# A change to a kernel

A Trainium2 kernel in raw Bass. Each change is traced through the code before it is run; then its result is given, and at the end why.

## The inputs

From the reference program:

~~~python
D_MODEL = 2048
BATCH = 1
SEQ = 512
DEPTH = 1
SB_HEADS = 8
SB_HEAD_DIM = 128
SB_WIDTH = SB_HEADS * SB_HEAD_DIM
SB_BLOCK = 128
HG_HEADS = 8
HG_KEY_DIM = 128
HG_VAL_DIM = 128
HG_K_WIDTH = HG_HEADS * HG_KEY_DIM
HG_V_WIDTH = HG_HEADS * HG_VAL_DIM
HG_CHUNK = 64
IN_COLS = 3 * SB_WIDTH + 2 * HG_K_WIDTH + 2 * HG_V_WIDTH + 2 * D_MODEL
D_FF = 5632
CONV_WIDTH = 3
EPS = 1e-6
kernel_name = "hybrid_stickbreaking_hgrn2_convffn"
_drawn_inputs = setup_inputs
def setup_inputs(seed: int = 0) -> dict:
    key = jax.random.key(seed)
    ks = jax.random.split(key, 16)
    f32 = jnp.float32
    nrm = lambda k, shape, s: jax.random.normal(k, shape, f32) * s
    return {
        "x": nrm(ks[0], (BATCH, SEQ, D_MODEL), 1.0),
        "g_mix": 1.0 + nrm(ks[1], (DEPTH, D_MODEL), 0.02),
        "w_in": nrm(ks[2], (DEPTH, D_MODEL, IN_COLS), D_MODEL ** -0.5),
        "g_q": 1.0 + nrm(ks[3], (DEPTH, SB_HEAD_DIM), 0.02),
        "g_k": 1.0 + nrm(ks[4], (DEPTH, SB_HEAD_DIM), 0.02),
        "lb_logits": nrm(ks[5], (DEPTH + 1, HG_K_WIDTH), 0.5),
        "g_hg_out": 1.0 + nrm(ks[6], (DEPTH, HG_VAL_DIM), 0.02),
        "p_a": nrm(ks[7], (DEPTH, SB_WIDTH, D_MODEL), SB_WIDTH ** -0.5),
        "p_b": nrm(ks[8], (DEPTH, HG_V_WIDTH, D_MODEL), HG_V_WIDTH ** -0.5),
        "w_o": nrm(ks[9], (DEPTH, D_MODEL, D_MODEL), D_MODEL ** -0.5),
        "g_ffn": 1.0 + nrm(ks[10], (DEPTH, D_MODEL), 0.02),
        "w_up": nrm(ks[11], (DEPTH, D_MODEL, 2 * D_FF), D_MODEL ** -0.5),
        "conv_w": nrm(ks[12], (DEPTH, CONV_WIDTH, 2 * D_FF), CONV_WIDTH ** -0.5),
        "conv_b": nrm(ks[13], (DEPTH, 2 * D_FF), 0.02),
        "w_down": nrm(ks[14], (DEPTH, D_FF, D_MODEL), D_FF ** -0.5),
    }
def setup_inputs(seed=0):
    import zlib
    import numpy as np
    out = dict(_drawn_inputs(seed))
    spreads = {}
    factors = {'g_mix': 4.102,
     'g_q': 28.393,
     'g_k': 26.674,
     'lb_logits': 2.908,
     'g_hg_out': 8.0,
     'g_ffn': 13.263,
     'conv_b': 13.085}
    for name, (base, spread) in spreads.items():
        noise = np.random.default_rng([zlib.crc32(name.encode()), seed]).standard_normal(out[name].shape)
        drawn = base * np.exp(spread * noise) if base else spread * noise
        out[name] = __import__('jax').numpy.asarray(drawn.astype(out[name].dtype))
    for name, factor in factors.items():
        out[name] = (out[name] * factor).astype(out[name].dtype)
    return out
~~~

## The kernel

This version passes the check below. Parts that the changes do not touch are left out, as marked.

~~~python
import numpy as np
import concourse.bass as bass
from concourse import mybir
F32 = mybir.dt.float32
F32R = mybir.dt.float32r
I32 = mybir.dt.int32
ALU = mybir.AluOpType
ACT = mybir.ActivationFunctionType
P = 128
SEQ = 512
DM = 2048
KT = DM // P
HEADS = 8
FF = 5632
FT = FF // P
# ... lines 16 to 22 left out
NB = SEQ // P
# ... lines 24 to 31 left out
GROUP = 4
# ... lines 33 to 35 left out
HALF = SEQ // 2
KP = KT // 2
CYCLE = KP + GROUP
RING = 6
SC = 4 * P
# ... lines 41 to 46 stand in the diff
        d += 1
        return (c, d - 1, GROUPS_F[g], True, True)
    slots, d = [], 0
    for f in range(FT):
# ... lines 51 to 64 left out
TABLE = feed_forward_slots()
SLOTS = len(TABLE)
# ... lines 67 to 73 left out
DOWNS = sorted((d, c) for t in TABLE if t[0] == "down" for c, d, _, _, last in t[1] if last)
# ... lines 75 to 83 left out
ROW = [0, 512, 896, 1152, 1280]
P_MIX, P_FFN, P_CONV = 0, KT, 2 * KT
P_LB0 = P_CONV + 2 * FT * 4
P_LB1 = P_LB0 + HEADS
P_GQ = P_LB1 + HEADS
# ... lines 89 to 95 stand in the diff
    def did(self, ins):
        ins.then_inc(self.sem, 1)
        self.n += 1
    def wait(self, back=0):
        self.eng.wait_ge(self.sem, self.base + (self.n - back))
def build_program(nc, x_t, wstream, wslots, wfirst, params, out_t):
# ... lines 102 to 104 left out
    T = SEQ * 4
    def sb(name, cols, at, dt=F32):
        return nc.alloc_sbuf_tensor_at(name, [P, cols], dt, offset=base + at)
# ... lines 108 to 111 left out
    R2 = R1 + 2 * KT * T
# ... lines 113 to 120 left out
    y_raw = sb("y_raw", KT * SEQ, R2)
    y_lo = sb("y_lo", KT * SEQ, R2, F32R)
    x_sq = sb("x_sq", KT * SEQ, R3)
    y_hi = sb("y_hi", KT * SEQ, R3, F32R)
    NZ = ROW[4]
    za = sb("za", NZ, R3)
    sp = sb("sp", NZ, R3 + 4 * NZ)
    sp_lo = sb("sp_lo", NZ, R3 + 4 * NZ, F32R)
# ... lines 129 to 134 stand in the diff
    pre = sb("pre", SEQ, at + NB * T + 4 * 6 * P + T)
    suf = sb("suf", SEQ, at + NB * T + 4 * 6 * P + 2 * T)
    assert at + NB * T + 4 * 6 * P + 3 * T <= R4
    tile = [R4 + j * T for j in range(12)]
    qn, kn, v_in, v_tok = (sb(n, SEQ, tile[j]) for j, n in enumerate(("qn", "kn", "v_in", "v_tok")))
    sq, ms, rs, tmp, r_tok, og = (sb(n, SEQ, tile[4 + j]) for j, n in
                                  enumerate(("sq", "ms", "rs", "tmp", "r_tok", "og")))
# ... lines 142 to 145 left out
    xr = [sb(f"xr{j}", SEQ, tile[j]) for j in range(2)]
    hb = [sb(f"hb{j}", SEQ, tile[10 + j]) for j in range(2)]
    c0 = R4 + 12 * T
    ident = sb("ident", P, c0)
# ... lines 150 to 156 stand in the diff
    K = 1024
    ring_at = [0, 7 * K, 14 * K, 21 * K, R1 + 46 * K, R1 + 53 * K]
    w4_raw = [sb(f"w4_raw{j}", WC, a) for j, a in enumerate(ring_at)]
    w4_lo = [sb(f"w4_lo{j}", WC, a, F32R) for j, a in enumerate(ring_at)]
    w4_hi = [sb(f"w4_hi{j}", WC, a + 4 * WC, F32R) for j, a in enumerate(ring_at)]
    VC = 7 * HALF
    kp_at = [R2 + 8 * VC * j for j in range(4)] + [32 * K, R1, R1 + 32 * K, R1 + 14 * K]
# ... lines 164 to 170 left out
    s_at = [R1 + 28 * K, R1 + 60 * K, R4 - 4 * T, R4 - 2 * T] + [R4 + 2 * T * j for j in range(4)]
    s_hi = [sb(f"s_hi{j}", SEQ, a, F32R) for j, a in enumerate(s_at)]
    s_raw = [sb(f"s_raw{j}", SEQ, a + T) for j, a in enumerate(s_at)]
    s_lo = [sb(f"s_lo{j}", SEQ, a + T, F32R) for j, a in enumerate(s_at)]
    PAD = 2
    a_pad = [sb("a_gate", SEQ + PAD, tile[8]), sb("a_val", SEQ + PAD, tile[8] + T + 32)]
    y_gate, y_val = sb("y_gate", SEQ, tile[10] + 64), sb("y_val", SEQ, tile[11] + 64)
# ... lines 178 to 183 stand in the diff
    ones = sb("ones", P, c0)
    c0 += 4 * P
    par = sb("par", NPAR, c0)
    c0 = (c0 + 4 * NPAR + 31) // 32 * 32
    lb = sb("lb", 4 * HEADS, c0)
    c0 += 16 * HEADS
    gq_s = sb("gq_s", 1, c0)
    wait_cell = sb("wait_cell", 1, c0 + 32)
# ... lines 192 to 194 left out
    ntri, nones, nmask = (sb(n, P, tile[j]) for j, n in enumerate(("ntri", "nones", "nmask")))
    bank = [nc.alloc_psum_tensor(f"bank{j}", [P, SEQ], F32) for j in range(8)]
    Z = bank[2:6]
    misc_a, misc_b = bank[6], bank[7]
    BANKS2, BANKS3 = [2, 3, 4, 5], [6, 7]
    sem = nc.alloc_semaphore
    w_in_slot = [sem(f"w_in_slot{j}") for j in range(WSLOTS)]
    w_hi_ready, w_ready = sem("w_hi_ready"), sem("w_ready")
    unit_done = sem("unit_done")
    tile_out = sem("tile_out")
    par_in = sem("par_in")
    x_arrived = [sem(f"x_arrived{j}") for j in range(8)]
    const_step, const_ready = sem("const_step"), sem("const_ready")
    u_hi_ready, u_ready, x_sq_ready = sem("u_hi_ready"), sem("u_ready"), sem("x_sq_ready")
    sumsq_ready, rms_sum, rms_ms, rms_rs, rms_step = (
        sem(n) for n in ("sumsq_ready", "rms_sum", "rms_ms", "rms_rs", "rms_step"))
    lb_exp, lb_max = sem("lb_exp"), sem("lb_max")
# ... lines 212 to 224 stand in the diff
    gate_in = [sem(f"gate_in{j}") for j in range(2)]
    gate_sig, m_raw_ready, m_hi_ready, m_ready = (
        sem("gate_sig"), sem("m_raw_ready"), sem("m_hi_ready"), sem("m_ready"))
    xr_in = [sem(f"xr_in{j}") for j in range(2)]
    h_stored = [sem(f"h_stored{j}") for j in range(2)]
    h_sq_ready, v_raw_ready, t_step, t_ready, v_hi_ready, v_ready = (
        sem("h_sq_ready"), sem("v_raw_ready"), sem("t_step"), sem("t_ready"), sem("v_hi_ready"), sem("v_ready"))
    w4_in = [sem(f"w4_in{j}") for j in range(RING)]
    w4_step, w4_sums, w4_hi_ready, w4_ready, slot_done = (
        sem("w4_step"), sem("w4_sums"), sem("w4_hi_ready"), sem("w4_ready"), sem("slot_done"))
    p1_ready, up_out, first_out, a_ready, dve4_step = (
        sem("p1_ready"), sem("up_out"), sem("first_out"), sem("a_ready"), sem("dve4_step"))
    pad_ready, conv_start, conv_ready, silu_ready = (
        sem("pad_ready"), sem("conv_start"), sem("conv_ready"), sem("silu_ready"))
    s_raw_ready, s_hi_ready, s_ready = sem("s_raw_ready"), sem("s_hi_ready"), sem("s_ready")
# ... lines 240 to 245 stand in the diff
    def col(t, j):
        return t[:, bass.ds(j, 1)] if not isinstance(j, int) else t[:, j:j + 1]
    def place(n):
        if isinstance(n, int):
            return n, n % RING, n // RING + 1
        i, c = n
        at_ = LOOP0 + c
# ... lines 253 to 267 left out
    def stage_of(d):
        if d < END:
            return stage[d % STAGES], added[d % STAGES], 16 * (d // STAGES + 1)
        j = (d - END) % END_STAGES
        return stage_end[j], added[STAGES + j], 16 * ((d - END) // END_STAGES + 1)
# ... lines 273 to 282 left out
    LEVEL_AT = {0: (0, 0), 1: (0, 256), 2: (1, 0), 3: (1, 256), 4: (0, 0), 5: (0, 256), 6: (1, 0)}
    ROUND = [(0, 1, 2, 3), (4, 5, 6)]
    with nc.Block() as block:
        @block.sync
        def _(sp_):
# ... lines 288 to 291 left out
            def load_slot(n, ring):
                sp_.dma_start(w4_raw[ring][:, 0:SC], wslots[n, :, :]
                              if isinstance(n, int) else wslots[bass.ds(n, 1), :, :]
                              .rearrange("o p c -> (o p) c")).then_inc(w4_in[ring], 16)
            XC = KT * SEQ // 8
            sp_.dma_start(par[:, :], params).then_inc(par_in, 16)
            load_unit(0, 0)
            for e in range(8):
                sp_.dma_start(x_in[:, e * XC:(e + 1) * XC], x_t[:, e * XC:(e + 1) * XC]).then_inc(x_arrived[e], 16)
                if e == 2:
                    load_unit(1, 1)
            load_unit(2, 2)
            load_unit(3, 3)
            with sp_.Fori(1, START4 // WSLOTS) as r:
                for slot in range(WSLOTS):
                    sp_.wait_ge(unit_done, r * WSLOTS + (slot + 1))
                    load_unit(r * WSLOTS + slot, slot)
            sp_.wait_ge(sums_step[3], 16 * NPRE)
            for n in range(NPRE):
                if n < RING:
                    sp_.wait_ge(unit_done, WSLOTS + START4 - WSLOTS + min(n, WSLOTS - 1) + 1)
                else:
                    sp_.wait_ge(slot_done, n - RING + 1)
                sp_.dma_start(w4_raw[n % RING][:, :], sums_dram[n, :, :]).then_inc(w4_in[n % RING], 16)
            with sp_.Fori(NPRE // RING, SLOTS // RING) as r:
# ... lines 317 to 322 stand in the diff
            def step(ins):
                nonlocal n
                ins.then_inc(const_step, 1)
                n += 1
# ... lines 327 to 345 left out
            def first_sums(stage_, batch):
                if stage_ > 0:
                    pool.wait_ge(sums_step[stage_ - 1], 16 * BATCH * (batch + 1))
                for n in range(batch * BATCH, (batch + 1) * BATCH):
                    def at_(j, k=1):
# ... lines 351 to 353 left out
                    if stage_ == 1:
                        pool.dma_start(at_(S1, 2), at_(A22, 2), accum_op=ALU.add).then_inc(sums_step[1], 16)
                    if stage_ == 2:
                        pool.dma_start(at_(S2), at_(S1), accum_op=ALU.add).then_inc(sums_step[2], 16)
                    if stage_ == 3:
                        pool.dma_start(at_(S4), at_(S2), accum_op=ALU.add).then_inc(sums_step[3], 16)
# ... lines 360 to 383 left out
            with pool.Fori(0, KT // 2 - 1) as r:
                for j in range(2):
                    pool.wait_ge(tile_out, r * 2 + (2 + TILES3 + j + 1))
                    pool.dma_start(cols(out_t, r * 2 + j), hb[j][:, :]).then_inc(h_stored[j], 16)
                    pool.dma_start(xr[j][:, :], cols(x_t, r * 2 + (j + 2))).then_inc(xr_in[j], 16)
            for j in range(2):
                c = KT - 2 + j
                pool.wait_ge(tile_out, 2 + TILES3 + c + 1)
                pool.dma_start(cols(out_t, c), hb[j][:, :]).then_inc(h_stored[j], 16)
            for j in range(2):
# ... lines 394 to 400 stand in the diff
                while seen < (d if d < END else d - END_STAGES + 2):
                    _, done, value = stage_of(seen)
# ... lines 403 to 409 stand in the diff
        def _(act):
            steps = Steps(act, act_step)
            def split_hi(n, slot, arrived):
                act.wait_ge(w_in_slot[slot], arrived)
                act.wait_ge(unit_done, n + 1)
                act.activation(w_hi[slot][:, :], w_raw[slot][:, :], ACT.Copy).then_inc(w_hi_ready, 1)
# ... lines 416 to 450 left out
            def inv_sqrt_start(ready, value, done):
                act.wait_ge(ready, value)
                steps.did(act.activation(rs[:, :], ms[:, :], ACT.Ln))
                steps.wait()
                act.activation(rs[:, :], rs[:, :], ACT.Exp, scale=-0.5).then_inc(done, 1)
            def squares_of(x, hi):
                steps.did(act.activation(sq[:, :], x, ACT.Square))
                steps.wait()
                act.activation(hi[:, :], sq[:, :], ACT.Copy).then_inc(sq_hi_ready, 1)
            def phase1_body(i):
                for hh in range(HEADS_PER_BODY):
                    def per(a, b):
                        return i * (HEADS_PER_BODY * a) + (hh * a + b)
# ... lines 464 to 466 left out
                    for p in range(HEAD_UNITS):
# ... lines 468 to 479 left out
                        if p == (7 if late else 3):
                            tile_ready(1)
                            squares_of(kn[:, :], sq_hi[0])
                        if p == (8 if late else 4):
                            inv_sqrt_start(ms_ready, per(3, 2), rs_ready)
                        if late and p == 9:
# ... lines 486 to 492 stand in the diff
                            steps.wait()
                            steps.did(act.activation(za[:, :], za[:, :], ACT.Exp, scale=-1.0))
                            steps.wait()
                            act.activation(za[:, :], za[:, :], ACT.Ln, bias=1.0).then_inc(log1p_ready, 1)
                        if p == 7 + 3 * late:
                            act.wait_ge(sp_ready, per(1, 1))
                            act.activation(sp_hi[:, :], sp[:, :], ACT.Copy).then_inc(sp_hi_ready, 1)
                        if p == 8 and not late:
                            act.wait_ge(vt_done, per(2, 1))
                            act.activation(v_tok[:, :], misc_b[:, :], ACT.Copy).then_inc(vt_ready, 1)
                        if p == 9 + 3 * late:
                            act.wait_ge(c_done, per(1, 1))
                            for b in range(NB):
                                ins = act.activation(S[:, b * SEQ + b * P:(b + 1) * SEQ], Z[b][:, b * P:SEQ], ACT.Exp)
                            ins.then_inc(prob_ready, 1)
# ... lines 508 to 510 left out
                            act.activation(rs[:, :], qn[:, :], ACT.Sigmoid).then_inc(sig_ready, 1)
                        if p == 10 + 3 * late:
                            act.wait_ge(mix_done, per(2, 1))
                            act.activation(cols(y_raw, per(1, 0)), misc_a[:, :], ACT.Copy).then_inc(act_step, 1)
                            steps.n += 1
# ... lines 516 to 521 stand in the diff
                            act.activation(rs[:, :], og[:, :], ACT.Sigmoid).then_inc(sig_ready, 1)
                        if p == 15 + late:
                            act.wait_ge(lev_done, per(2, 2))
                            act.activation(S[:, P:SEQ], Z[2][:, 0:3 * P], ACT.Copy)
                            act.activation(S[:, SEQ + 2 * P:2 * SEQ], Z[3][:, 0:2 * P], ACT.Copy)
                            act.activation(S[:, 2 * SEQ + 3 * P:3 * SEQ], Z[3][:, 2 * P:3 * P],
                                           ACT.Copy).then_inc(cross_ready, 1)
# ... lines 529 to 542 left out
            for c in range(4):
                if c == 2:
                    act.wait_ge(yb_ready, HEADS)
                if c == 0:
                    steps.wait()
                act.activation(y_hi[:, c * YC:(c + 1) * YC], y_raw[:, c * YC:(c + 1) * YC],
                               ACT.Copy).then_inc(y_hi_ready, 1)
            load_tables(SIGMOID_SET)
            with act.Fori(0, KT // 2) as i:
                for c in range(2):
                    for p in range(2):
# ... lines 554 to 557 left out
                        if p == 1:
                            act.wait_ge(m_raw_ready, i * 2 + (c + 1))
                            act.activation(cols(m_hi, i * 2 + c), cols(m_raw, i * 2 + c),
                                           ACT.Copy).then_inc(m_hi_ready, 1)
            def tile3(c):
# ... lines 563 to 566 left out
                at_ = SEQ * (1 - c % 2)
# ... lines 568 to 570 left out
            def hi_kp(i):
                act.wait_ge(t_ready, i + 1)
                act.activation(v_hi[i][:, 0:3 * HALF], v_raw[i % 3][:, 0:3 * HALF], ACT.Copy)
                act.activation(v_hi[i][:, 3 * HALF:VC], t_raw[:, :], ACT.Copy).then_inc(v_hi_ready, 1)
            def hi_slot(n):
                if exists(n):
                    at_, ring, loads = place(n)
                    if is_up(n) and not summed(n):
                        act.wait_ge(w4_sums, ups_before(n) + 1)
                    else:
                        act.wait_ge(w4_in[ring], loads * 16)
                    width = WC if is_up(n) else SC
                    act.activation(w4_hi[ring][:, 0:width], w4_raw[ring][:, 0:width], ACT.Copy).then_inc(w4_hi_ready, 1)
# ... lines 584 to 610 left out
            def conv_term(n, f, which):
# ... lines 612 to 615 left out
                at_ = fn * 4 + (P_CONV + 4 * FT * which)
# ... lines 617 to 624 left out
            def take_down(n, d, slots_done):
                act.wait_ge(slot_done, slots_done)
                if d < END:
                    act.wait_ge(stage_free, down_of(n, d + 1))
                elif d >= END + END_STAGES:
                    act.wait_ge(stage_free, STAGES + d - END_STAGES + 1)
                act.activation(stage_of(d)[0][:, :], bank[GROUP + d % GROUP][:, :], ACT.Copy).then_inc(down_out, 1)
            act.sem_inc(down_out, GROUP)
            def position(n):
                hi_slot(later(n, 3))
                at_ = n if isinstance(n, int) else LOOP0 + n[1]
# ... lines 636 to 685 left out
                if f == FT - 1:
# ... lines 687 to 690 left out
                        silu(n, f)
                    if q == KP + 2:
                        s_high(n, f)
                    if KP < q <= CYCLE:
# ... lines 695 to 701 stand in the diff
            with act.Fori(0, LOOPS) as i:
                for c in range(BODY):
# ... lines 704 to 710 stand in the diff
            def split_lo(n, slot):
                dve.wait_ge(w_hi_ready, n + 1)
                dve.tensor_tensor(w_lo[slot][:, :], w_raw[slot][:, :], w_hi[slot][:, :].bitcast(F32),
                                  ALU.subtract).then_inc(w_ready, 1)
# ... lines 715 to 727 left out
            steps.wait()
            for j, at_ in enumerate((P_LB0, P_LB1)):
                dve.tensor_tensor(lb[:, (2 + j) * HEADS:(3 + j) * HEADS], par[:, at_:at_ + HEADS],
                                  lb[:, 0:HEADS], ALU.subtract).then_inc(lb_max, 1)
            XC = KT * SEQ // 4
            split_lo(0, 0)
            for k in range(KT):
                dve.wait_ge(u_hi_ready, k + 1)
                dve.scalar_tensor_tensor(out=cols(u_lo, k), in0=cols(x_in, k), scalar=col(par, P_MIX + k),
                                         in1=cols(u_hi, k).bitcast(F32), op0=ALU.mult,
                                         op1=ALU.subtract).then_inc(u_ready, 1)
                if k == 7:
                    split_lo(1, 1)
            split_lo(2, 2)
            dve.wait_ge(const_ready, 1)
            dve.tensor_copy(ident_r[:, :], ident[:, :])
# ... lines 744 to 750 stand in the diff
            dve.wait_ge(x_sq_ready, 4)
            steps.did(dve.tensor_tensor(x_sq[:, 2 * XC:3 * XC], x_sq[:, 2 * XC:3 * XC],
                                        x_sq[:, 3 * XC:4 * XC], ALU.add))
            split_lo(4, 0)
            steps.wait()
            steps.did(dve.tensor_tensor(x_sq[:, 0:XC], x_sq[:, 0:XC], x_sq[:, 2 * XC:3 * XC], ALU.add))
            steps.wait()
            steps.did(dve.tensor_tensor(x_sq[:, 0:XC // 2], x_sq[:, 0:XC // 2], x_sq[:, XC // 2:XC], ALU.add))
            steps.wait()
            dve.tensor_tensor(sq[:, :], x_sq[:, 0:SEQ], x_sq[:, SEQ:2 * SEQ], ALU.add).then_inc(sumsq_ready, 1)
            dve.wait_ge(lb_exp, 1)
            steps.did(dve.tensor_tensor(lb[:, 2 * HEADS:3 * HEADS], lb[:, 0:HEADS], lb[:, HEADS:2 * HEADS], ALU.add))
            steps.wait()
            steps.did(dve.reciprocal(lb[:, 3 * HEADS:4 * HEADS], lb[:, 2 * HEADS:3 * HEADS]))
            steps.wait()
            steps.did(dve.tensor_tensor(lb[:, 0:HEADS], lb[:, 0:HEADS], lb[:, 3 * HEADS:4 * HEADS], ALU.mult))
            steps.wait()
            steps.did(dve.tensor_scalar(lb[:, HEADS:2 * HEADS], lb[:, 0:HEADS], -1.0, 1.0, ALU.mult, ALU.add))
            STEPS0 = steps.n
            def mean_square(psum, width, done):
                dve.tensor_scalar(ms[:, :], psum[:, :], 1.0 / width, EPS, ALU.mult, ALU.add).then_inc(done, 1)
            def newton(st, out):
                st.did(dve.tensor_tensor(tmp[:, :], rs[:, :], rs[:, :], ALU.mult))
                st.wait()
                st.did(dve.tensor_tensor(tmp[:, :], tmp[:, :], ms[:, :], ALU.mult))
                st.wait()
                st.did(dve.tensor_scalar(tmp[:, :], tmp[:, :], -0.5, 1.5, ALU.mult, ALU.add))
                st.wait()
                st.did(dve.tensor_tensor(out, tmp[:, :], rs[:, :], ALU.mult))
                st.wait()
# ... lines 781 to 787 left out
            def level(L):
                m = 1 << L
                X = halves(xl[:, L * SEQ:(L + 1) * SEQ], m)
                F_, G_ = halves(pre, m), halves(suf, m)
                Q, K = halves(qn, m), halves(kn, m)
# ... lines 793 to 805 stand in the diff
            def select(rnd):
                for L in ROUND[rnd]:
                    m, g = 1 << L, 64 >> L
                    zb, at_ = LEVEL_AT[L]
                    mask = lmask[:, L * 64:(L + 1) * 64].rearrange("p (j r) -> p j r", j=g) \
                        .bitcast(I32).unsqueeze(1).broadcast_to((P, NB, g, m))
                    data = Z[zb][:, at_:at_ + 256].rearrange("p (b j r) -> p b j r", b=NB, j=g)
                    ins = dve.copy_predicated(diagonal(m), mask, data)
                    if rnd == 0 or L != ROUND[rnd][-1]:
                        steps.did(ins)
                        steps.wait()
                        dve.memset(wait_cell[:, :], 0.0)
                if rnd == 0:
                    mask = ident[:, :].bitcast(I32).unsqueeze(1).broadcast_to((P, NB, P))
                    ins = dve.copy_predicated(diagonal(0), mask,
                                              Z[2][:, :].rearrange("p (b t) -> p b t", b=NB))
                ins.then_inc(sel_ready, 1)
            def last_gate(i, hh):
# ... lines 824 to 827 left out
                dve.tensor_tensor(g_out[1][:, :], bank[(hh * HEAD_TILES - 1) % 2][:, :], r_tok[:, :],
                                  ALU.mult).then_inc(tile_out, 1)
            def phase1_body(i):
                for hh in range(HEADS_PER_BODY):
                    def per(a, b):
                        return i * (HEADS_PER_BODY * a) + (hh * a + b)
                    def take(t, out):
                        dve.wait_ge(unit_done, per(HEAD_UNITS, WSLOTS + 2 * t + 2))
                        b = t if late and t < 4 else (hh * HEAD_TILES + t) % 2
                        dve.tensor_tensor(out, bank[b][:, :], r_tok[:, :], ALU.mult).then_inc(tile_out, 1)
# ... lines 838 to 842 left out
                    def squares_lo(k):
                        dve.wait_ge(sq_hi_ready, per(3, k))
                        dve.tensor_tensor(sq_lo[:, :], sq[:, :], sq_hi[k == 3][:, :].bitcast(F32),
                                          ALU.subtract).then_inc(sq_ready, 1)
# ... lines 847 to 853 left out
                    for p in range(HEAD_UNITS):
# ... lines 855 to 868 left out
                        if p == 3 and not late:
                            take(1, kn[:, :])
                            squares_lo(2)
                            normed(1, qn[:, :], gq_s[:, :]).then_inc(qk_ready, 1)
                        if p in ((6, 7, 19) if late else (2, 4, 18)):
                            k = {6: 1, 7: 2, 19: 3}[p] if late else {2: 1, 4: 2, 18: 3}[p]
                            if k == 2 and late:
                                squares_lo(2)
                                normed(1, qn[:, :], gq_s[:, :]).then_inc(qk_ready, 1)
                            dve.wait_ge(ssq_done, per(3, k))
                            mean_square(misc_a, P, ms_ready)
                        if late and p == 8:
                            take(3, pre[:, :])
                        if p == (8 if late else 5):
# ... lines 883 to 888 stand in the diff
                            dve.wait_ge(log1p_ready, per(1, 1))
                            for b in range(NB):
                                ins = dve.scalar_tensor_tensor(out=sp[:, ROW[b]:ROW[b + 1]], in0=Z[b][:, b * P:SEQ],
                                                               scalar=0.0, in1=za[:, ROW[b]:ROW[b + 1]],
                                                               op0=ALU.max, op1=ALU.add)
                            ins.then_inc(sp_ready, 1)
                        if p == 8 + 3 * late:
                            dve.wait_ge(sp_hi_ready, per(1, 1))
                            dve.tensor_tensor(sp_lo[:, :], sp[:, :], sp_hi[:, :].bitcast(F32),
                                              ALU.subtract).then_inc(sp_lo_ready, 1)
# ... lines 899 to 901 left out
                        if p == 10 + 2 * late:
                            dve.wait_ge(sig_ready, per(3, 1))
                            steps.did(dve.tensor_scalar(pre[:, :], pre[:, :], col(lb, per(1, HEADS)),
                                                        col(lb, per(1, 0)), ALU.mult, ALU.add))
                            dve.wait_ge(sig_ready, per(3, 2))
                            dve.tensor_tensor(qn[:, :], qn[:, :], rs[:, :], ALU.mult).then_inc(silu_done, 1)
                            steps.wait()
                            steps.did(dve.tensor_scalar(kn[:, :], pre[:, :], -1.0, 1.0, ALU.mult, ALU.add))
                            steps.wait()
# ... lines 911 to 919 stand in the diff
                        if p == 13 + late:
                            take(6, og[:, :])
                            level(4)
                            level(5)
                        if p == 14 + late:
# ... lines 925 to 927 left out
                            dve.tensor_tensor(og[:, :], og[:, :], rs[:, :], ALU.mult).then_inc(silu_done, 1)
# ... lines 929 to 934 left out
                            steps.wait(2)
# ... lines 936 to 939 left out
                            steps.wait()
                            dve.tensor_scalar(cq[:, 2 * P:3 * P], cq[:, 4 * P:5 * P],
                                              pre[:, 2 * P - 1:2 * P], None, ALU.mult).then_inc(xl_ready, 1)
# ... lines 943 to 953 left out
                        if p == 19 + late:
                            yb = cols(y_raw, per(1, HEADS))
                            steps.did(normed(3, yb, col(par, P_GH)))
                            steps.wait()
                            dve.wait_ge(silu_done, per(2, 2))
                            dve.tensor_tensor(yb, yb, og[:, :], ALU.mult).then_inc(yb_ready, 1)
# ... lines 960 to 968 left out
            for c in range(4):
# ... lines 970 to 973 left out
                dve.tensor_tensor(y_lo[:, c * YC:(c + 1) * YC], y_raw[:, c * YC:(c + 1) * YC],
                                  y_hi[:, c * YC:(c + 1) * YC].bitcast(F32), ALU.subtract).then_inc(y_ready, 1)
# ... lines 976 to 997 left out
            def tile3(c):
                j, i = c % 2, c // 2
                done = START3 + 2 * c + 2 if i < KP - 1 else START4 - 1 + j
# ... lines 1001 to 1008 left out
            def part(t, j, n=1):
# ... lines 1010 to 1029 left out
            def sums(n):
                if not exists(n) or not is_up(n) or summed(n):
                    return
                at_, ring, loads = place(n)
# ... lines 1034 to 1044 left out
            def lo_slot(n):
                if exists(n):
                    at_, ring, loads = place(n)
# ... lines 1048 to 1103 left out
            def conv_tap(n, f, which, tap):
                fn = group_of(n, f)
                y, at_ = (y_gate, y_val)[which], fn * 4 + (P_CONV + 4 * FT * which)
# ... lines 1107 to 1111 left out
                ins = dve.scalar_tensor_tensor(out=y[:, :], in0=a_pad[which][:, PAD - 2 + tap:PAD - 2 + tap + SEQ],
# ... lines 1113 to 1130 left out
            def position(n):
                sums(later(n, 3))
                lo_slot(later(n, 2))
                at_ = n if isinstance(n, int) else LOOP0 + n[1]
# ... lines 1135 to 1207 left out
            for n in range(LOOP0):
                position(n)
            with dve.Fori(0, LOOPS) as i:
                for c in range(BODY):
# ... lines 1212 to 1217 stand in the diff
            def three(out, slot, kk, hi, lo, first, last):
                wh = w_hi[slot][:, kk * P:(kk + 1) * P]
                wl = w_lo[slot][:, kk * P:(kk + 1) * P]
                nc.tensor.matmul(out, wh, hi, start=first, stop=False)
                nc.tensor.matmul(out, wh, lo, start=False, stop=False)
                return nc.tensor.matmul(out, wl, hi, start=False, stop=last)
            def unit(n, slot, b, hi, lo, k0, first, last, ready=None, step=None, halfway=None):
                pe.wait_ge(w_ready, n + 1)
                for kk in range(UK):
                    if ready is not None and kk % step == 0:
                        pe.wait_ge(ready, (k0 + kk) // step + 1)
                    ins = three(bank[b][:, :], slot, kk, cols(hi, k0 + kk), cols(lo, k0 + kk),
# ... lines 1230 to 1232 left out
                ins.then_inc(unit_done, 1)
# ... lines 1234 to 1238 left out
            def to_tokens():
                for b in range(NB):
                    ins = nc.tensor.transpose(misc_b[:, b * P:(b + 1) * P], v_in[:, b * P:(b + 1) * P], ident[:, :])
                ins.then_inc(vt_done, 1)
            def mix(out):
                for b in range(NB):
                    ins = nc.tensor.matmul(out[:, b * P:SEQ], v_tok[:, b * P:(b + 1) * P],
                                           S[:, b * SEQ + b * P:(b + 1) * SEQ], start=b == 0, stop=b == NB - 1,
                                           skip_group_check=True)
# ... lines 1248 to 1253 stand in the diff
                        blk = xl[:, L * SEQ + b * P:L * SEQ + (b + 1) * P]
                        right = halves(blk, m, P)[:, :, 1, :]
                        dst = Z[zb][:, at_ + b * 64:at_ + (b + 1) * 64].rearrange("p (j r) -> p j r", r=m)
                        ins = nc.tensor.matmul(dst, blk, right, start=True, stop=True)
                return ins
# ... lines 1259 to 1262 left out
            def phase1_body(i):
                for hh in range(HEADS_PER_BODY):
                    def per(a, b):
                        return i * (HEADS_PER_BODY * a) + (hh * a + b)
                    late = int(isinstance(i, int) and hh == 0)
                    for p in range(HEAD_UNITS):
                        t, half = divmod(p, 2)
                        if half == 0 and not (late and t in (2, 3)):
                            pe.wait_ge(tile_out, per(HEAD_TILES, t + 1))
                        unit(per(HEAD_UNITS, p), (hh * HEAD_UNITS + p) % WSLOTS, t if late and t < 4 else (hh * HEAD_TILES + t) % 2,
                             u_hi, u_lo, UK * half, half == 0, half == 1,
                             u_ready if late and p < 2 else None, 1, sum_x if late and p == 4 else None)
                        if p in ((6, 7, 19) if late else (2, 4, 18)):
                            pe.wait_ge(sq_ready, per(3, {6: 1, 7: 2, 19: 3}[p] if late else {2: 1, 4: 2, 18: 3}[p]))
                            sum_split_squares(sq_hi[p >= 18]).then_inc(ssq_done, 1)
                        if p == 6 + 3 * late:
                            if late:
# ... lines 1280 to 1289 stand in the diff
                            to_tokens()
                        if p == 9 + 3 * late:
                            pe.wait_ge(sp_lo_ready, per(1, 1))
                            for b in range(NB):
                                for b2 in range(b, NB):
                                    for part in (sp_hi, sp_lo):
                                        ins = nc.tensor.matmul(Z[b][:, b2 * P:SEQ],
# ... lines 1297 to 1299 left out
                            ins.then_inc(c_done, 1)
                        if p == 10 + 3 * late:
                            pe.wait_ge(prob_ready, per(1, 1))
                            pe.wait_ge(vt_ready, per(2, 1))
                            mix(misc_a)
                        if p == 12 + late:
                            pe.wait_ge(tile_out, per(HEAD_TILES, 2 + 5 + 1))
# ... lines 1307 to 1315 stand in the diff
                            pe.wait_ge(sel_ready, per(2, 1))
                            nc.tensor.matmul(Z[2][:, 0:3 * P], kc[:, 0:P], cq[:, 0:3 * P], start=True, stop=True)
                            nc.tensor.matmul(Z[3][:, 0:2 * P], kc[:, P:2 * P], cq[:, 3 * P:5 * P], start=True, stop=True)
                            nc.tensor.matmul(Z[3][:, 2 * P:3 * P], kc[:, 2 * P:3 * P], cq[:, 5 * P:6 * P],
# ... lines 1320 to 1335 left out
            def unit3(i, p, c, half):
                if half == 0:
                    pe.wait_ge(tile_out, i * 2 + (TILES3 + c + 1))
                pe.wait_ge(m_ready, UK * (half + 1))
# ... lines 1340 to 1345 left out
            def up_slot(n):
                _, f, kp = entry(n)
                at_, ring, loads = place(n)
# ... lines 1349 to 1354 left out
                pe.wait_ge(w4_ready, at_ + 1)
                for w, x, b, half in PRODUCTS:
                    out = bank[4 * (f == 1) + b][:, half * HALF:(half + 1) * HALF]
                    wh, wl = (t[ring][:, w * P:(w + 1) * P] for t in (w4_hi, w4_lo))
                    xh, xl_ = (t[kp][:, x * HALF:(x + 1) * HALF] for t in (v_hi, v_lo))
                    nc.tensor.matmul(out, wh, xh, start=kp == 0 and half == 0, stop=False, skip_group_check=True)
# ... lines 1361 to 1366 stand in the diff
                pe.wait_ge(first_out, 1)
                pe.wait_ge(w4_ready, at_ + 1)
# ... lines 1369 to 1374 stand in the diff
                        sh, sl = s_hi[f % 8][:, :], s_lo[f % 8][:, :]
                        nc.tensor.matmul(out, wh, sh, start=first and f == fs[0], stop=False)
                        nc.tensor.matmul(out, wh, sl, start=False, stop=False)
                        ins = nc.tensor.matmul(out, wl, sh, start=False, stop=last and f == fs[-1])
                        kk += 1
                ins.then_inc(slot_done, 1)
            def slot4(n):
# ... lines 1382 to 1385 left out
                if isinstance(n, int) and n == 3:
                    pe.wait_ge(tile_out, 2 + TILES3 + KT)
                    pe.wait_ge(sumsq_ready, 2)
                    sum_squares(bank[7], tmp[:, :]).then_inc(rms_sum, 1)
# ... lines 1390 to 1450 left out
    out = nc.dram_tensor("out_t", (P, KT * SEQ), F32, kind="ExternalOutput").ap()
# ... lines 1452 to 1454 left out
~~~

## The check

Each version is built for the chip and then run in the instruction-level simulator with its race detector on. The run must end, and the outputs must be finite and agree with the reference within bounds. A version can fail by a data race, a semaphore race, a deadlock, NaN or inf, wrong values, a read of memory that it has not written, or a refusal by the build. The simulator fills memory that was never written with NaN and refuses most reads of bytes that still belong to an earlier tile. The race detector takes semaphore waits and drains, with what follows from them, as order. Queue order serves between TensorE's matmuls and transposes, except in the row-tile case below; on another engine it does not order a compute instruction's write after an earlier compute instruction's read, whatever the distance. It also counts as data races, when nothing orders them, two engines on one PSUM bank and 32-partition quadrant, reads included; two matmuls from different row tiles of one tiling mode into one bank and quadrant; and two Pool instructions in which different Q7 cores both read or both write the same 16 partitions, the cores being counted from each operand's start partition. A wait on an engine's compute instruction covers its earlier compute instructions. Most reads of SBUF or PSUM bytes last written under another tensor's name are refused, padding included.

## Change 1, to the kernel above

~~~diff
--- before.py
+++ after.py
@@ -41,6 +41,7 @@
 WC = 7 * P
 GROUPS_F = [[0, 1]] + [list(range(4 * g + 2, 4 * g + 6)) for g in range(10)] + [[FT - 2, FT - 1]]
 STAGES, END_STAGES, END = 2, 8, 168
+LAST = 2
 def feed_forward_slots():
     def whole(c, g):
         nonlocal d
@@ -89,7 +90,7 @@
 P_GK, P_GH = P_GQ + 1, P_GQ + 2
 NPAR = P_GQ + 3
 EXP_LN_SET, SIGMOID_SET = 6, 2
-DVE_STEPS1, ACT_STEPS1 = 110, 18
+DVE_STEPS1, ACT_STEPS1 = 108, 18
 class Steps:
     def __init__(self, eng, sem):
         self.eng, self.sem, self.base, self.n = eng, sem, 0, 0
@@ -129,6 +130,9 @@
     sp_hi = sb("sp_hi", NZ, R3 + 8 * NZ, F32R)
     xl = sb("xl", LEVELS * SEQ, R3)
     at = R3 + 12 * NZ
+    NP = SEQ + SEQ // 2
+    prod, prod_lo = sb("prod", NP, 32 * 1024), sb("prod_lo", NP, 32 * 1024, F32R)
+    prod_hi = sb("prod_hi", NP, 32 * 1024 + 4 * NP, F32R)
     S = sb("S", NB * SEQ, at)
     cq = sb("cq", 6 * P, at + NB * T)
     kc = sb("kc", SEQ, at + NB * T + 4 * 6 * P)
@@ -150,7 +154,7 @@
     ntri_r = sb("ntri_r", P, c0 + 4 * P, F32R)
     nones_r = sb("nones_r", P, c0 + 8 * P, F32R)
     ident_r = sb("ident_r", P, c0 + 12 * P, F32R)
-    nmask_r = sb("nmask_r", P, c0 + 16 * P, F32R)
+    mask = sb("mask", P, c0 + 16 * P)
     ones_r = sb("ones_r", P, c0 + 20 * P, F32R)
     lmask = sb("lmask", LEVELS * 64, c0 + 24 * P)
     c1 = c0 + 24 * P + 4 * LEVELS * 64
@@ -178,6 +182,8 @@
     stage = [sb(f"stage{j}", SEQ, c0 + 64 + T * j) for j in range(STAGES)]
     assert c0 + 64 + STAGES * T <= c1
     stage_end = [sb(f"stage_end{j}", SEQ, R2 + T * j) for j in range(END_STAGES)]
+    part_sum = sb("part_sum", LAST * SEQ, R2 + T * END_STAGES)
+    last_out = sb("last_out", LAST * SEQ, R2 + T * (END_STAGES + LAST))
     u_sum, v_sum, g_sum = sb("u_sum", HALF, 28 * K), sb("v_sum", HALF, 29 * K), sb("g_sum", SEQ, 30 * K)
     r_tok4 = sb("r_tok4", SEQ, 46 * K)
     c0 = c1
@@ -212,13 +218,14 @@
     sq_hi_ready, sq_ready, ssq_done, ms_ready, rs_ready = (
         sem("sq_hi_ready"), sem("sq_ready"), sem("ssq_done"), sem("ms_ready"), sem("rs_ready"))
     qk_ready, vt_done, vt_ready = sem("qk_ready"), sem("vt_done"), sem("vt_ready")
-    z_done, log1p_ready, sp_ready = sem("z_done"), sem("log1p_ready"), sem("sp_ready")
+    z_done, z_masked, log1p_ready, sp_ready = sem("z_done"), sem("z_masked"), sem("log1p_ready"), sem("sp_ready")
     sp_hi_ready, sp_lo_ready, c_done, prob_ready = (
         sem("sp_hi_ready"), sem("sp_lo_ready"), sem("c_done"), sem("prob_ready"))
     mix_done, sig_ready, silu_done = sem("mix_done"), sem("sig_ready"), sem("silu_done")
     xl_ready, lev_done, sel_ready, cross_ready = (
         sem("xl_ready"), sem("lev_done"), sem("sel_ready"), sem("cross_ready"))
     yb_ready = sem("yb_ready")
+    prod_ready, prod_hi_ready, prod_lo_ready = sem("prod_ready"), sem("prod_hi_ready"), sem("prod_lo_ready")
     sums_step = [sem(f"sums_step{j}") for j in range(4)]
     gate_stored = [sem(f"gate_stored{j}") for j in range(2)]
     y_hi_ready, y_ready = sem("y_hi_ready"), sem("y_ready")
@@ -240,6 +247,8 @@
     down_out = sem("down_out")
     added = [sem(f"added{j}") for j in range(STAGES + END_STAGES)]
     stage_free = sem("stage_free")
+    part_sum_in, half_done, last_ready, last_stored = (
+        sem("part_sum_in"), sem("half_done"), sem("last_ready"), sem("last_stored"))
     act_step, dve_step = sem("act_step"), sem("dve_step")
     def cols(t, j, n=SEQ):
         return t[:, bass.ds(j * n, n)] if not isinstance(j, int) else t[:, j * n:(j + 1) * n]
@@ -317,6 +326,21 @@
                 for ring in range(RING):
                     sp_.wait_ge(slot_done, r * RING + (ring + 1 - RING))
                     load_slot(r * RING + ring, ring)
+            _, c = DOWNS[-LAST]
+            d = max(d for d, c_ in DOWNS[:-LAST] if c_ >= c)
+            for e in range(d + 1 - STAGES, d + 1):
+                _, done, value = stage_of(e)
+                sp_.wait_ge(done, value)
+            sp_.wait_ge(slot_done, SLOTS - RING)
+            sp_.dma_start(part_sum[:, :], out_t[:, c * SEQ:]).then_inc(part_sum_in, 16)
+            sp_.wait_ge(last_ready, 1)
+            sp_.dma_start(out_t[:, c * SEQ:(c + 1) * SEQ], last_out[:, 0:SEQ]).then_inc(last_stored, 16)
+            for half in range(2):
+                at_ = SEQ + HALF * half
+                sp_.wait_ge(last_ready, 2 + half)
+                sp_.dma_start(out_t[:, c * SEQ + at_:c * SEQ + at_ + HALF],
+                              last_out[:, at_:at_ + HALF]).then_inc(last_stored, 16)
+            sp_.wait_ge(last_stored, 16 * 3)
         @block.gpsimd
         def _(pool):
             n = 0
@@ -394,7 +418,7 @@
                 pool.wait_ge(h_stored[j], 16 * KT // 2)
             pool.sem_inc(stage_free, STAGES)
             seen = 0
-            for d, c in DOWNS:
+            for d, c in DOWNS[:-LAST]:
                 buf, done, _ = stage_of(d)
                 pool.wait_ge(down_out, GROUP + d + 1)
                 pool.dma_start(out_t[:, c * SEQ:(c + 1) * SEQ], buf[:, :], accum_op=ALU.add).then_inc(done, 16)
@@ -403,7 +427,7 @@
                     pool.wait_ge(done, value)
                     pool.sem_inc(stage_free, 1)
                     seen += 1
-            for d in range(seen, len(DOWNS)):
+            for d in range(seen, len(DOWNS) - LAST):
                 _, done, value = stage_of(d)
                 pool.wait_ge(done, value)
         @block.scalar
@@ -486,7 +510,7 @@
                             act.wait_ge(vt_done, per(2, 1))
                             act.activation(v_tok[:, :], misc_b[:, :], ACT.Copy).then_inc(vt_ready, 1)
                         if p == 6 + 3 * late:
-                            act.wait_ge(z_done, per(1, 1))
+                            act.wait_ge(z_masked, per(1, 1))
                             for b in range(NB):
                                 ins = act.activation(za[:, ROW[b]:ROW[b + 1]], Z[b][:, b * P:SEQ], ACT.Abs)
                             steps.did(ins)
@@ -516,6 +540,8 @@
                         if p == 12 + late:
                             act.wait_ge(vt_done, per(2, 2))
                             act.activation(v_tok[:, :], misc_b[:, :], ACT.Copy).then_inc(vt_ready, 1)
+                            act.wait_ge(prod_ready, per(2, 2))
+                            act.activation(prod_hi[:, :], prod[:, :], ACT.Copy).then_inc(prod_hi_ready, 1)
                         if p == 13 + late:
                             tile_ready(6)
                             act.wait_ge(silu_done, per(2, 1))
@@ -695,7 +721,7 @@
                         take_down(n, d0 + q - KP - 1, slots_done)
                     if q > CYCLE:
                         for c, d, _, _, last in TABLE[n - 1][1]:
-                            if last:
+                            if last and d < len(DOWNS) - LAST:
                                 take_down(n, d, slots_done)
             for n in range(LOOP0):
                 position(n)
@@ -704,7 +730,6 @@
                     position((i, c))
             for n in range(LOOP_END, SLOTS):
                 position(n)
-            take_down(SLOTS, len(DOWNS) - 1, SLOTS)
         @block.vector
         def _(dve):
             steps = Steps(dve, dve_step)
@@ -744,7 +769,7 @@
             dve.tensor_copy(ntri_r[:, :], ntri[:, :])
             dve.tensor_copy(nones_r[:, :], nones[:, :])
             dve.tensor_copy(ones_r[:, :], ones[:, :])
-            steps.did(dve.tensor_copy(nmask_r[:, :], nmask[:, :]))
+            steps.did(dve.tensor_copy(mask[:, :], nmask[:, :]))
             dve.wait_ge(x_sq_ready, 2)
             steps.did(dve.tensor_tensor(x_sq[:, 0:XC], x_sq[:, 0:XC], x_sq[:, XC:2 * XC], ALU.add))
             split_lo(3, 3)
@@ -793,13 +818,15 @@
                 g = SEQ // (2 * m)
                 if L == 0:
                     steps.did(dve.tensor_copy(G_[:, :, 0, :], F_[:, :, 1, :]))
-                    steps.did(dve.tensor_copy(X[:, :, 0, :], K[:, :, 0, :]))
                 else:
                     steps.did(dve.tensor_tensor(X[:, :, 0, :], K[:, :, 0, :], G_[:, :, 0, :], ALU.mult))
                     steps.did(dve.tensor_tensor(G_[:, :, 0, :], G_[:, :, 0, :],
                                                 F_[:, :, 1, m - 1:m].broadcast_to((P, g, m)), ALU.mult))
                 steps.did(dve.tensor_tensor(X[:, :, 1, :], Q[:, :, 1, :], F_[:, :, 1, :], ALU.mult))
-                steps.wait(1)
+                steps.wait(L > 0)
+                if L == 0:
+                    pairs = prod[:, SEQ:NP].rearrange("p (g r) -> p g r", r=1)
+                    dve.tensor_tensor(pairs, X[:, :, 1, :], K[:, :, 0, :], ALU.mult).then_inc(prod_ready, 1)
                 steps.did(dve.tensor_tensor(F_[:, :, 1, :], F_[:, :, 1, :],
                                             F_[:, :, 0, m - 1:m].broadcast_to((P, g, m)), ALU.mult))
                 steps.wait()
@@ -883,6 +910,12 @@
                             normed(2, kn[:, :], col(par, P_GK)).then_inc(qk_ready, 1)
                             if not late:
                                 take(2, v_in[:, :])
+                        if p == 6 + 3 * late:
+                            dve.wait_ge(z_done, per(1, 1))
+                            for b in range(NB):
+                                ins = dve.tensor_tensor(Z[b][:, b * P:(b + 1) * P], Z[b][:, b * P:(b + 1) * P],
+                                                        mask[:, :], ALU.add)
+                            ins.then_inc(z_masked, 1)
                         if p == 7 + 3 * late:
                             if not late:
                                 take(3, pre[:, :])
@@ -911,9 +944,13 @@
                             dve.wait_ge(silu_done, per(2, 1))
                         if p == 11 + late:
                             take(5, v_in[:, :])
+                            dve.tensor_tensor(prod[:, 0:SEQ], qn[:, :], kn[:, :], ALU.mult).then_inc(prod_ready, 1)
                             level(0)
                             level(1)
                         if p == 12 + late:
+                            dve.wait_ge(prod_hi_ready, per(1, 1))
+                            dve.tensor_tensor(prod_lo[:, :], prod[:, :], prod_hi[:, :].bitcast(F32),
+                                              ALU.subtract).then_inc(prod_lo_ready, 1)
                             level(2)
                             level(3)
                             dve.sem_inc(xl_ready, 1)
@@ -1212,6 +1249,19 @@
                     position((i, c))
             for n in range(LOOP_END, SLOTS):
                 position(n)
+            dve.wait_ge(part_sum_in, 16)
+            dve.wait_ge(slot_done, SLOTS - 1)
+            dve.tensor_tensor(last_out[:, 0:SEQ], bank[GROUP + DOWNS[-2][0] % GROUP][:, :], part_sum[:, 0:SEQ],
+                              ALU.add).then_inc(last_ready, 1)
+            for half in range(2):
+                at_ = HALF * half
+                if half == 0:
+                    dve.wait_ge(half_done, 1)
+                else:
+                    dve.wait_ge(slot_done, SLOTS)
+                dve.tensor_tensor(last_out[:, SEQ + at_:SEQ + at_ + HALF],
+                                  bank[half][:, 0:HALF],
+                                  part_sum[:, SEQ + at_:SEQ + at_ + HALF], ALU.add).then_inc(last_ready, 1)
         @block.tensor
         def _(pe):
             pe.sem_inc(unit_done, WSLOTS)
@@ -1248,6 +1298,8 @@
                 ins.then_inc(mix_done, 1)
             def levels(rnd):
                 for L in ROUND[rnd]:
+                    if L == 0:
+                        continue
                     m = 1 << L
                     zb, at_ = LEVEL_AT[L]
                     for b in range(NB):
@@ -1280,10 +1332,8 @@
                                 pe.wait_ge(const_ready, 1)
                             pe.wait_ge(qk_ready, per(2, 2))
                             for b in range(NB):
-                                nc.tensor.matmul(Z[b][:, b * P:SEQ], kn[:, b * P:(b + 1) * P], qn[:, b * P:SEQ],
-                                                 start=True, stop=False, skip_group_check=True)
-                                ins = nc.tensor.matmul(Z[b][:, b * P:(b + 1) * P], ident_r[:, :], nmask_r[:, :],
-                                                       start=False, stop=True, skip_group_check=True)
+                                ins = nc.tensor.matmul(Z[b][:, b * P:SEQ], kn[:, b * P:(b + 1) * P], qn[:, b * P:SEQ],
+                                                       start=True, stop=True, skip_group_check=True)
                             ins.then_inc(z_done, 1)
                         if p == 7 + late:
                             pe.wait_ge(tile_out, per(HEAD_TILES, 2 + 2 + 1))
@@ -1307,9 +1357,13 @@
                             to_tokens()
                         if p == 13 + late:
                             pe.wait_ge(xl_ready, per(2, 1))
-                            for b in range(NB):
-                                nc.tensor.matmul(Z[2][:, b * P:(b + 1) * P], kn[:, b * P:(b + 1) * P],
-                                                 qn[:, b * P:(b + 1) * P], start=True, stop=True)
+                            pe.wait_ge(prod_lo_ready, per(1, 1))
+                            for part in (prod_hi, prod_lo):
+                                nc.tensor.matmul(Z[2][:, :], ones_r[:, :], part[:, 0:SEQ],
+                                                 start=part is prod_hi, stop=part is prod_lo)
+                            for part in (prod_hi, prod_lo):
+                                nc.tensor.matmul(Z[0][:, 0:NP - SEQ], ones_r[:, :], part[:, SEQ:NP],
+                                                 start=part is prod_hi, stop=part is prod_lo)
                             levels(0).then_inc(lev_done, 1)
                         if p == 15 + late:
                             pe.wait_ge(xl_ready, per(2, 2))
@@ -1361,6 +1415,19 @@
                     nc.tensor.matmul(out, wh, xl_, start=False, stop=False, skip_group_check=True)
                     ins = nc.tensor.matmul(out, wl, xh, start=False, stop=kp == KP - 1, skip_group_check=True)
                 ins.then_inc(slot_done, 1)
+            def in_halves(ring, at_, fs, first):
+                for half in range(2):
+                    here = slice(HALF * half, HALF * (half + 1))
+                    out = bank[half][:, 0:HALF]
+                    for kk, f in enumerate(fs, at_):
+                        wh, wl = (t[ring][:, kk * P:(kk + 1) * P] for t in (w4_hi, w4_lo))
+                        sh, sl = s_hi[f % 8][:, here], s_lo[f % 8][:, here]
+                        nc.tensor.matmul(out, wh, sh, start=first and f == fs[0], stop=False)
+                        nc.tensor.matmul(out, wh, sl, start=False, stop=False)
+                        ins = nc.tensor.matmul(out, wl, sh, start=False, stop=not first and f == fs[-1])
+                    if half == 0 and not first:
+                        ins.then_inc(half_done, 1)
+                return ins
             def down_slot(n):
                 at_, ring, loads = place(n)
                 kk = 0
@@ -1369,6 +1436,9 @@
                 for c, d, fs, first, last in entry(n)[1]:
                     pe.wait_ge(s_ready, group_of(n, fs[-1] + 1))
                     pe.wait_ge(down_out, down_of(n, d + 1))
+                    if d == DOWNS[-1][0]:
+                        ins = in_halves(ring, kk, fs, first)
+                        continue
                     out = bank[GROUP + d % GROUP][:, :]
                     for f in fs:
                         wh, wl = (t[ring][:, kk * P:(kk + 1) * P] for t in (w4_hi, w4_lo))
~~~

### Trace

1. Hunks in order.
 - `LAST = 2`, and `DVE_STEPS1` goes 110→108.
 - `prod`/`prod_lo` go at 32 KiB and `prod_hi` at 35 KiB. `nmask_r` becomes the F32 tensor `mask`.
 - `part_sum` is at R2+16 KiB and `last_out` at R2+20 KiB.
 - Semaphores are added: z_masked, three prod ones, and four for the ending.
 - SP gets an ending that reads and writes two `out_t` tiles. Pool drops the last two accumulates.
 - ACT waits `z_masked`, makes `prod_hi`, and skips two `take_down` calls.
 - DVE: level 0 loses one copy and gains a product. The mask is added in PSUM, and `prod`, `prod_lo` and the final adds appear.
 - PE: the mask matmul is gone. Diagonal and level 0 come from ones matmuls, and the last down tile is computed in halves in banks 0 and 1.

2. Mask. PE writes `Z[b][:, b*P:SEQ]` with start=True and increments `z_done`. DVE waits for it, adds `mask` to the diagonal block and increments `z_masked`, for which ACT waits before `Abs`. DVE reads Z next after `log1p_ready`, which follows ACT. The operand pair is one PSUM and one SBUF input with fp32 output, which is legal. Are the written bits intact for the later accumulation onto Z? The Trainium skill's PSUM page says Vector writes neither set nor clear them, and that a matmul without the first flag accumulates onto engine data where the bit is set. The start=True matmul set them over exactly those columns. `ident_r.T @ nmask_r` was the same matrix.

3. Is `mask` ready at its first read? Its copy is counted by `steps.did`, and the later `steps.wait()` calls in the prologue cover it. `select` assigns its own local `mask`, so the outer name is unaffected.

4. Can the `z_done` wait on DVE deadlock? Non-late p=6: PE needs `tile_out` at 4, of which 2 look like an initial credit, so takes 0 and 1; take(2) is already done at p=5. DVE already waits at p=4 for `ssq_done`, which follows PE's unit 4, so the weight splits run at least that far ahead. Late p=9: take(3) was issued at p=8. No cycle is visible.

5. Step counts. ACT per head: 3 squares, 3 logs, Abs, Exp and the y copy make 9; 18 means two heads per body. DVE loses one `did` per head in level 0, hence 2 per body, and 108 agrees. The new product and mask instructions use other semaphores.

6. Level 0. `steps.wait(L > 0)` is wait(0) here, so `X[...,1,:]` has landed before the product reads it, and its read of F and the copy's read are done before F is overwritten. For L>0 it is still wait(1). The pair product puts pair b*64+j at `prod` column SEQ+b*64+j. The ones matmul sends it to `Z[0]` column b*64+j, which is where `LEVEL_AT[0]=(0,0)` is read by `select`. The column sum stands on every partition and the predicate picks row t-1. The old value was sum K[even]·Q[odd]·F[odd], the same. The diagonal sum of `qn*kn` is in `Z[2]` column t and `ident` picks row t.

7. Is the untouched half of `xl[:, 0:SEQ]` read? `levels` skips L=0, the printed reader. Bank Z[0]: the level 0 pair finishes both its matmuls before level 1 sets start=True at column 256, so cleared bits harm nothing.

8. `prod` handshake for head h. DVE increments `prod_ready` twice, ACT waits per(2,2), i.e. 2 then 4, and DVE waits `prod_hi_ready` 1 before writing `prod_lo` in place. PE waits `prod_lo_ready`. The next head's overwrite follows PE's reads if `select` comes after `lev_done`; that wait is left out of the print, though `select` could not read the levels without it. The name order is prod, then prod_lo, then prod again before any read. Cycle check at p=12: DVE waits for ACT, ACT for `vt_done`, PE for unit 12 and take(5), which DVE issued at p=11. It closes as in step 4. `qn` and `kn` have landed through `silu_done` and `steps.wait()`.

9. Place of `prod`: 768·4 = 3072 bytes, twice, so 32–38 KiB. The four weight slots hold 8 tiles of 128 columns, raw and high: 8 KiB each, 32 KiB in all if low shares raw as elsewhere. That declaration is left out, so this stays a residual doubt. R1 is at least 48 KiB by `r_tok4` at 46 KiB.

10. Ending table. Up slots 44·8 = 352 and down slots 16·44/4 = 176 make 528. Old ACT code took only the last d after the loop, so only one tile ends in slot 527. With full slots, the final 6 f's of tiles 8..15 are merged: 184 downs, d=0..183, with END=168. Tile 14 (d=182) ends in slot 526, which also has tile 15's first two f's. Slot 527 has its last four. So `first` is true, then false, and `half_done` fires once. In slot 526 `kk`=2 enters `in_halves` correctly, and the `continue` is at the last entry.

11. Banks. Tile 14 sits in bank 4+182%4 = 6, read by DVE after `slot_done` 527. Halves use banks 0 and 1, start=True once each, and DVE reads bank 0 while PE writes bank 1. Could an up reader still be on banks 0 or 1? PE earlier waited `s_ready` through f=43 for tile 8, and s is derived from those banks. `down_out` for d=183 needs 184 = 4+180 takes; 182 happen.

12. Memory and DRAM ordering. `part_sum` lies over a v tile (R2+14..28 KiB); SP waits `slot_done` 522, and the last 20 slots are downs. Previous adds to tiles 14 and 15 are d=158 and 159; SP waits `added[0]`, `added[1]` at 16·80. Could d=160 fill that count? Its stage buffer waits for `stage_free`, given after d=158 completed. Later Pool adds touch tiles 0..13 only. The final stores follow `last_ready`, hence `part_sum_in`, so read precedes write; `last_stored` is awaited at 48 for three DMAs. Pool's remaining waits cover d up to 181.

13. Weighing. The riskiest new access is the in-place `prod_lo` and its reuse by the next head, closed by `prod_hi_ready`, `prod_lo_ready` and the level-done chain. The unseen use of 32–38 KiB is the main remaining doubt. No fault follows from the printed lines, so the forecast is a pass.

Verdict before the run: it passes the check (chance of passing: 80 in 100).

### Result

The version passed the check. It also gave the right result on a Trainium2 chip.

## Why change 1 passed

A near version deadlocked:

~~~text
DeadlockException: Deadlock detected!
simulate(): machine quiescent with 47 timeline(s) still parked — deadlock:
  core 0 I-11940: parked on SemWait { wait: SyncWait { sync_type: semaphore, id: 189, ant_name: Some("w4_ready"), wait_mode: sem_ge_imm, wait_value: Some(1), wait_reg: None }, receive_overhead_ns: 29 }
  core 0 I-11957
~~~

From that version to this one:

~~~diff
--- before.py
+++ after.py
@@ -316,4 +316,15 @@
                     sp_.wait_ge(unit_done, r * WSLOTS + (slot + 1))
                     load_unit(r * WSLOTS + slot, slot)
+            sp_.wait_ge(sums_step[3], 16 * NPRE)
+            for n in range(NPRE):
+                if n < RING:
+                    sp_.wait_ge(unit_done, WSLOTS + START4 - WSLOTS + min(n, WSLOTS - 1) + 1)
+                else:
+                    sp_.wait_ge(slot_done, n - RING + 1)
+                sp_.dma_start(w4_raw[n % RING][:, :], sums_dram[n, :, :]).then_inc(w4_in[n % RING], 16)
+            with sp_.Fori(NPRE // RING, SLOTS // RING) as r:
+                for ring in range(RING):
+                    sp_.wait_ge(slot_done, r * RING + (ring + 1 - RING))
+                    load_slot(r * RING + ring, ring)
             _, c = DOWNS[-LAST]
             d = max(d for d, c_ in DOWNS[:-LAST] if c_ >= c)
@@ -331,15 +342,4 @@
                               last_out[:, at_:at_ + HALF]).then_inc(last_stored, 16)
             sp_.wait_ge(last_stored, 16 * 3)
-            sp_.wait_ge(sums_step[3], 16 * NPRE)
-            for n in range(NPRE):
-                if n < RING:
-                    sp_.wait_ge(unit_done, WSLOTS + START4 - WSLOTS + min(n, WSLOTS - 1) + 1)
-                else:
-                    sp_.wait_ge(slot_done, n - RING + 1)
-                sp_.dma_start(w4_raw[n % RING][:, :], sums_dram[n, :, :]).then_inc(w4_in[n % RING], 16)
-            with sp_.Fori(NPRE // RING, SLOTS // RING) as r:
-                for ring in range(RING):
-                    sp_.wait_ge(slot_done, r * RING + (ring + 1 - RING))
-                    load_slot(r * RING + ring, ring)
         @block.gpsimd
         def _(pool):
~~~

The fragile place is SP's position of the new ending. SP's waits run in program order, and `sp_.wait_ge(done, value)` and `sp_.wait_ge(slot_done, SLOTS - RING)` become true only after nearly the whole down projection. In this version they follow the `NPRE` loads and the `Fori(NPRE // RING, SLOTS // RING)` refills, so every slot load has been issued before SP parks.

The near version placed the ending before those loads. SP then parks first on `added`, which needs Pool's down accumulates. These need `down_out`, which needs down slots on PE, which need `w4_ready`; and that needs `w4_in` from the loads still behind SP's wait. The message agrees: a wait on `w4_ready` with `wait_value: Some(1)`, the value of `pe.wait_ge(w4_ready, at_ + 1)` at `at_` = 0, so likely PE at its first ring slot. The deciding rule comes from the code and the message: a queue cannot pass a wait whose condition its own later DMAs must produce.

Once placed last, the ending is ordered: `part_sum_in` before the DVE adds, `last_ready` before each store, `last_stored` at 16 * 3.

The trace in hindsight. The forecast was right. Step 12 decided the ending's data order, through `added`, `slot_done`, `part_sum_in` and `last_stored`, but no step asked whether SP's ring loads stand ahead of those waits, the risk that the near version shows. Recounted: 352 + 176 = 528 slots, `SLOTS - RING` = 522, 16 * 80 on `added`, 3072 bytes for `prod`, 182 takes plus 4 credits against the 184 needed. Steps 4, 5, 7, 8, 9 and 10 rested partly on left-out lines: the initial credits, the head count, other readers of `xl`, the wait before `select`, the weight slot size and the slot table. The pass settles the doubt over 32 to 38 KiB in step 9 and the reuse of `prod` in step 8; the chip run gave the right result.

To carry over. When waits on late work are added to a queue that also issues the loads feeding that work, check that every such load precedes the waits in that queue's program order, then check the data order of the new accesses.
